# A change to a kernel

A Trainium2 kernel in Tile for eight cores. Each change is traced through the code before it is run; then its result is given, and at the end why.

## The inputs

From the reference program:

~~~python
D_MODEL = 1024
BATCH = 1
SEQ = 512
DEPTH = 1
N_HEADS = 8
HEAD_DIM = 64
ATTN_WIDTH = N_HEADS * HEAD_DIM
IDX_HEADS = 4
IDX_DIM = 64
TOPK_MAX = 256
Q_BLOCK = 128
POOL_WINDOWS = (2, 4, 8, 16)
POOL_GROUPS = 4
POOL_GROUP_DIM = 128
POOL_WIDTH = POOL_GROUPS * POOL_GROUP_DIM
D_FF = 2816
CONV_WIDTH = 3
EPS = 1e-6
N_MOD = 6
IN_SIZES = (ATTN_WIDTH, ATTN_WIDTH, ATTN_WIDTH,
            IDX_HEADS * IDX_DIM, IDX_DIM, IDX_HEADS,
            POOL_WIDTH,
            D_MODEL, D_MODEL)
IN_TOTAL = sum(IN_SIZES)
kernel_name = "hybrid_dsa_pool_convffn_block"
_drawn_inputs = setup_float32
def setup_float32(seed: int = 0) -> dict:
    key = jax.random.key(0)
    ks = jax.random.split(key, 20)
    f = jnp.float32
    D = D_MODEL
    nrm = lambda k, shape, fan: jax.random.normal(k, shape, f) * (fan ** -0.5)
    return {
        "x": jax.random.normal(ks[0], (BATCH, SEQ, D), f),
        "c": jax.random.normal(ks[1], (BATCH, D), f),
        "w_ada": nrm(ks[2], (DEPTH, D, N_MOD * D), D) * 0.5,
        "b_ada": jax.random.normal(ks[3], (DEPTH, N_MOD * D), f) * 0.02,
        "norm1_g": 1.0 + 0.05 * jax.random.normal(ks[4], (DEPTH, D), f),
        "w_in": nrm(ks[5], (DEPTH, D, IN_TOTAL), D),
        "q_norm_g": 1.0 + 0.05 * jax.random.normal(ks[6], (DEPTH, HEAD_DIM), f),
        "k_norm_g": 1.0 + 0.05 * jax.random.normal(ks[7], (DEPTH, HEAD_DIM), f),
        "w_attn_br": nrm(ks[8], (DEPTH, ATTN_WIDTH, D), ATTN_WIDTH),
        "w_pool_grp": nrm(ks[9], (DEPTH, POOL_GROUPS, POOL_GROUP_DIM, POOL_GROUP_DIM), POOL_GROUP_DIM),
        "pool_scale": 1.0 + 0.1 * jax.random.normal(ks[10], (DEPTH, POOL_WIDTH), f),
        "w_pool_br": nrm(ks[11], (DEPTH, POOL_WIDTH, D), POOL_WIDTH),
        "w_out": nrm(ks[12], (DEPTH, D, D), D),
        "norm2_g": 1.0 + 0.05 * jax.random.normal(ks[13], (DEPTH, D), f),
        "w_up": nrm(ks[14], (DEPTH, D, 2 * D_FF), D),
        "conv_w": nrm(ks[15], (DEPTH, CONV_WIDTH, 2 * D_FF), CONV_WIDTH),
        "conv_b": jax.random.normal(ks[16], (DEPTH, 2 * D_FF), f) * 0.02,
        "w_down": nrm(ks[17], (DEPTH, D_FF, D), D_FF),
    }
def setup_float32(seed=0):
    import zlib
    import numpy as np
    out = dict(_drawn_inputs(seed))
    spreads = {}
    factors = {'norm1_g': 3.005,
     'q_norm_g': 8.0,
     'k_norm_g': 8.0,
     'pool_scale': 3.569,
     'norm2_g': 3.736,
     'conv_b': 8.0}
    for name, (base, spread) in spreads.items():
        noise = np.random.default_rng([zlib.crc32(name.encode()), seed]).standard_normal(out[name].shape)
        drawn = base * np.exp(spread * noise) if base else spread * noise
        out[name] = __import__('jax').numpy.asarray(drawn.astype(out[name].dtype))
    for name, factor in factors.items():
        out[name] = (out[name] * factor).astype(out[name].dtype)
    return out
def setup_inputs():
    return {k: jnp.asarray(v).astype(jnp.bfloat16) for k, v in setup_float32(0).items()}
~~~

## The kernel

This version passes the check below. Parts that the changes do not touch are left out, as marked.

~~~python
import ml_dtypes
import numpy as np
import concourse.bass as bass
import concourse.tile as tile
from concourse import mybir
BF = mybir.dt.bfloat16
F32 = mybir.dt.float32
I16 = mybir.dt.int16
I32 = mybir.dt.int32
A = mybir.AluOpType
AF = mybir.ActivationFunctionType
X = mybir.AxisListType.X
ALL = ("core_a", "core_b", "hbm")
NEG = -1e30
MASKED = -1e37
TAKEN = -(2.0**126)
HUGE = 3e38
STEPS = (343.0, 49.0, 7.0, 1.0)
SPAN = 2401.0
EPS = 1e-6
def input_shard_spec():
    return {
        "x": (None, ALL, None),
        "c": (None, ALL),
        "w_ada": (None, ALL, None),
        "w_attn_br": (None, None, ALL),
        "w_pool_br": (None, None, ALL),
    }
def _constants():
    eye = np.eye(128, dtype=np.float32)
    p = np.arange(128)
    ident = np.concatenate([eye, eye[:, :64] + eye[:, 64:]], 1)
    negi = np.where(eye[:, :64] + eye[:, 64:] > 0, NEG, 0.0)
    base = np.concatenate([ident, negi], 1)
    eye2 = ident[:, 128:192]
    later = np.concatenate([p[:, None] <= p[None, :], np.ones((128, 384))], 1)
    search = np.concatenate([np.tile(eye2, (1, 2)), -1024 * eye2, TAKEN * eye2, later], 1)
    sel = np.zeros((8, 128, 32), np.float32)
    for r in range(8):
        top = p < 64
        many = 64 * r + p % 64 >= 128
        sel[r, :, 0] = np.where(top, -1e-37, 1e-37)
        sel[r, :, 1] = many
        sel[r, :, 2] = np.where(many, TAKEN / 2, HUGE)
        sel[r, :, 3] = 1
        j = [np.where(top, 1, 2), np.where(top, 3, 4), np.where(top, 5, 6)]
        for c in range(3):
            sel[r, :, 4 + c] = j[c] * STEPS[0] + 0.5 - 2
            sel[r, :, 8 + c] = 256 if c == 2 else 384
            for i in range(3):
                sel[r, :, 12 + 4 * i + c] = j[c] * (STEPS[i + 1] - STEPS[i])
        sel[r, :, 7] = 1 - 2
        sel[r, :, 24:32] = np.arange(8)
    band = np.zeros((8, 128, 272), np.float32)
    for r in range(8):
        w = 2 << (r // 2)
        s, t = p[:, None], p[None, :]
        inside = (t >= s) & (t - s < w)
        band[r, :, 0:128] = inside / np.minimum(t + 1, w) - eye
        band[r, :, 128:256] = inside / w - eye
        e = np.arange(16)[None, :]
        band[r, :, 256:272] = (e + 128 - s < w) / w
    key = np.arange(512)
    causal = np.zeros((8, 64, 1024), np.float32)
    for r in range(8):
        late = key[None, :] > (64 * r + np.arange(64))[:, None]
# ... lines 67 to 74 left out
    return (
        base.astype(bf), band.astype(bf), causal.astype(bf), aug.astype(bf),
        np.tile(eye2, (1, 2)).astype(np.float32), search.astype(bf), sel,
    )
def kernel(tc: tile.TileContext, ins: dict, outs: list) -> None:
    nc = tc.nc
    V, S, T, P = nc.vector, nc.scalar, nc.tensor, nc.gpsimd
# ... lines 82 to 85 left out
    with tc.sbuf_pool(name="sb", bufs=1) as sb, tc.psum_pool(name="ps", bufs=1) as pp, tc.manual_schedule():
        def sbt(shape, dt, name, tag=None):
            return sb.tile(shape, dt, name=name, tag=tag or name)
        def bank(i, name, shape=(128, 512), dt=F32):
            return pp.tile(list(shape), dt, name=name, tag=f"bank{i}")
        def load(dst, src):
            nc.sync.dma_start(out=dst, in_=src)
        zero = sbt([128, 512], BF, "zero")
# ... lines 94 to 97 left out
        ct = sbt([128, 1], BF, "ct")
        load(ct[:], ins["c"].rearrange("o p -> p o"))
        wa = sbt([128, 6144], BF, "wa")
        wad = ins["w_ada"][0]
        load(wa[:, 0:2048], wad[:, 0:2048])
        xo = sbt([64, 1024], BF, "xo")
        S.dma_start(out=xo[:], in_=ins["x"][0])
        cb = sbt([128, 256], BF, "cb")
        load(cb[:], base_d[:, :])
        ident, i2, negi = cb[:, 0:128], cb[:, 128:192], cb[:, 192:256]
        veca = sbt([56, 128], BF, "veca")
        def rows(name):
            return ins[name].rearrange("o (k p) -> (o k) p", p=128)
        S.dma_start(out=veca[0:8, :], in_=rows("norm1_g"))
        S.dma_start(out=veca[8:56, :], in_=rows("b_ada"))
        w_in = ins["w_in"][0].rearrange("(k p) n -> p k n", p=128)
        widx = sbt([128, 8, 324], BF, "widx")
        load(widx[:], w_in[:, :, 1536:1860])
        pid = nc.sync.partition_id()
        causal = sbt([64, 1024], BF, "causal")
        load(causal[:], causal_d[bass.ds(pid, 1), :, :].rearrange("o p f -> (o p) f"))
        i2f = sbt([128, 128], F32, "i2f")
        load(i2f[:], i2f_d[:, :])
        wq = sbt([128, 8, 256], BF, "wq")
        gqk = sbt([64, 2], BF, "gqk")
# ... lines 123 to 125 left out
        csr = sbt([128, 768], BF, "csr")
        i2b, cntz, takz, later = csr[:, 0:128], csr[0:64, 128:192], csr[0:64, 192:256], csr[:, 256:768]
        csl = sbt([128, 32], F32, "csl")
        wg = sbt([128, 8, 256], BF, "wg")
# ... lines 130 to 135 left out
        wup = sbt([128, 8, 704], BF, "wup")
        wout = sbt([128, 8, 1024], BF, "wout")
        w_down = ins["w_down"][0].rearrange("(r q) n -> q r n", r=8)
        wd = [sbt([128, 8, 1024], BF, f"wd{j}") for j in range(2)]
        def gate(dst):
            P.memset(dst, 0.0)
        def load_heads():
            for i, off in enumerate((0, 512, 1024, 1860)):
                load(wq[:, :, 64 * i : 64 * i + 64], w_in[:, :, bass.ds(pid * 64 + off, 64)])
            load(csr[:], search_d[:, :])
            load(csl[:], sel_d[bass.ds(pid, 1), :, :].rearrange("o p f -> (o p) f"))
            load(gqk[:, 0:1], ins["q_norm_g"].rearrange("o p -> p o"))
            load(gqk[:, 1:2], ins["k_norm_g"].rearrange("o p -> p o"))
            aug = aug_d[bass.ds(pid, 1), :, :].rearrange("o p f -> (o p) f")
            load(qT[64:66, :], aug[:, 0:512])
            load(kT[64:66, :], aug[:, 512:1024])
            load(band[:], band_d[bass.ds(pid, 1), :, :].rearrange("o p f -> (o p) f"))
        def load_branches():
            load(vecb[0:8, :], rows("norm2_g"))
            load(vecb[8:12, :], rows("pool_scale"))
            load(cvv[0:2, :], ins["conv_b"].rearrange("o (h n) -> (o h) n", h=2)[:, bass.ds(pid * 352, 352)])
            cwd = ins["conv_w"][0].rearrange("j (h n) -> j h n", h=2)
            for j in range(3):
                load(cvv[2 + 2 * j : 4 + 2 * j, :], cwd[j, :, bass.ds(pid * 352, 352)])
            for i, off in enumerate((2372, 3396)):
                load(wg[:, :, 128 * i : 128 * i + 128], w_in[:, :, bass.ds(pid * 128 + off, 128)])
            load(wgrp[:], ins["w_pool_grp"][0].rearrange("g c d -> c g d"))
            load(wpb[:], ins["w_pool_br"][0].rearrange("(g d) n -> d g n", d=128))
            load(wa[:, 2048:6144], wad[:, 2048:6144])
            for h in range(2):
                load(wbr[64 * h : 64 * h + 64, :, :], ins["w_attn_br"][0].rearrange("(r d) n -> d r n", d=64))
            for h in range(2):
                load(xh[64 * h : 64 * h + 64, :], ins["x"][0, :, 512 * h : 512 * h + 512])
            w_up = ins["w_up"][0].rearrange("(k p) n -> p k n", p=128)
            for h in range(2):
                load(wup[:, :, 352 * h : 352 * h + 352], w_up[:, :, bass.ds(pid * 352 + 2816 * h, 352)])
            load(wout[:], ins["w_out"][0].rearrange("(k p) n -> p k n", p=128))
        def load_down(j, parts):
            n = 128 if j < 2 else 96
            for c in parts:
                load(wd[j][0:n, 2 * c : 2 * c + 2, :], w_down[128 * j : 128 * j + n, 2 * c : 2 * c + 2, :])
        mg1 = sbt([128, 8, 16], F32, "mg1")
        mg2 = sbt([128, 8, 32], F32, "mg2")
        hT = sbt([128, 8, 8, 64], BF, "hT")
        kiT = sbt([128, 8, 2, 64], BF, "kiT")
        pooled = sbt([64, 8, 512], BF, "pooled")
        mk = sbt([64, 8, 512], BF, "mk")
        oall = sbt([128, 8, 256], BF, "oall")
        mT = sbt([128, 8, 64], BF, "mT")
        h2T = [sbt([128, 8, 256], BF, f"h2T{i}") for i in range(2)]
        actA = [sbt([128, 8, 64], BF, f"actA{j}") for j in range(3)]
        fall = [sbt([128, 8, 256], BF, f"fall{j}") for j in range(2)]
        shared = [mg1, mg2, hT, kiT, pooled, mk, oall, mT, *h2T, *actA, *fall]
        G = [list(range(8))]
        with tc.collective(replica_groups=G, shared_outs=[t[:] for t in shared], sems=17) as cc:
            sems = list(cc.sems)
            warm_count = [0]
            def warm(b, n):
                warm_count[0] += 1
                t = bank(b, f"warm{warm_count[0]}")
                for _ in range(n):
                    T.matmul(t[:], lhsT=zero[:, 0:128], rhs=zero[:], start=True, stop=True)
            def send(dst, src, pattern="R p f -> S p R f"):
                s = sems.pop(0)
                return dst, s, cc.remote_dma_broadcast_einops(dst, src, remote_sem=s, repeat=pattern)
            def send_all(dst, src):
                s = sems.pop(0)
                return dst, s, cc.remote_dma_broadcast_einops(dst, src, remote_sem=s, rearrange="R p S f -> S p R f")
            def recv(handle):
                dst, s, inc = handle
                cc.wait_inc(s, inc, acquire=[dst])
# ... lines 207 to 212 left out
            def mod_partials(ps, first, n):
                for t in range(n):
                    for h in range(2):
                        T.matmul(
                            ps[:, t : t + 1], lhsT=wa[:, 128 * (first + t) : 128 * (first + t) + 128],
                            rhs=scp[:, h : h + 1], start=h == 0, stop=h == 1,
                        )
# ... lines 220 to 222 left out
            V.tensor_copy(mp1[:], psm[:])
            x_mg1 = send(mg1[:], mp1[:])
            gate(wq[0:1, 0, 0:1])
            load_heads()
            qb = sbt([128, 2, 2, 128], BF, "qb")
            P.memset(qb[:], 0.0)
            junk = sbt([128, 1024], BF, "junk")
            ss = sbt([64, 1], F32, "ss")
            S.activation(junk[0:64, :], xo[:], AF.Square, accum_out=ss[:])
            mhalf = sbt([128, 8], F32, "mhalf")
            V.memset(mhalf[:], -0.5)
            ms = sbt([64, 1], F32, "ms")
            V.tensor_scalar(out=ms[:], in0=ss[:], scalar1=1.0 / 1024, scalar2=EPS, op0=A.mult, op1=A.add)
            rstd = sbt([64, 1], F32, "rstd")
            P.tensor_tensor(out=rstd[:], in0=ms[:], in1=mhalf[0:64, 0:1], op=A.pow)
            recv(x_mg1)
            i2w = sbt([128, 4, 128], F32, "i2w")
            for i, step in enumerate(STEPS):
                P.tensor_scalar(out=i2w[:, i, :], in0=i2f[:], scalar1=step, scalar2=0.0, op0=A.mult, op1=A.add)
            dg = sbt([64, 2, 64], BF, "dg")
            V.tensor_scalar(out=dg[:, 0, :], in0=ident[0:64, 0:64], scalar1=rstd[:], scalar2=None, op0=A.mult)
            V.scalar_tensor_tensor(
                out=dg[:, 1, :], in0=ident[0:64, 0:64], scalar=rstd[:], in1=dg[:, 0, :], op0=A.mult, op1=A.subtract
            )
            psv = bank(2, "psv", (128, 56), BF)
            T.transpose(psv[:], veca[:], ident[0:56, 0:56])
            vt = sbt([128, 56], F32, "vt")
            S.copy(vt[:], psv[:])
            psx = bank(1, "psx")
            for k in range(8):
                for h in range(2):
# ... lines 254 to 286 left out
            def rows_of(src, k):
                return src[k // 4][:, 64 * (k % 4) : 64 * (k % 4) + 64]
# ... lines 289 to 291 left out
            def index_keys(which):
                for n in which:
                    src, k = parts[n]
                    for g in range(2):
                        T.matmul(
                            psk[64 * g : 64 * g + 64, :], lhsT=widx[:, k, 256:320], rhs=rows_of(src, k),
                            start=n == 0, stop=n == 15,
                        )
# ... lines 300 to 320 left out
            V.tensor_tensor(out=kp[:, 1, :], in0=psk[:], in1=kp[:, 0, :], op=A.subtract)
            x_ki = send(kiT[:].rearrange("p r h t -> p r (h t)"), kp[:].rearrange("p h t -> p (h t)"))
            x_h = [
                send(hT[:, 4 * i : 4 * i + 4, :, :], hhi[i][:].rearrange("p (k t) -> p k t", k=4), "R p k t -> S p k R t")
                for i in range(2)
            ]
            warm(7, 8)
            for g in range(2):
                rs = slice(64 * g, 64 * g + 64)
                for m in range(2):
                    S.copy(qb[rs, 0, m, rs], psi[m][rs, :])
                    V.tensor_tensor(out=qb[rs, 1, m, rs], in0=psi[m][rs, :], in1=qb[rs, 0, m, rs], op=A.subtract)
            wp = sbt([128, 2], F32, "wp")
            for g in range(2):
                rs = slice(64 * g, 64 * g + 64)
                V.tensor_copy(wp[rs, :], psw[rs, :].rearrange("p (j g) -> p j g", g=2)[:, :, g])
            recv(x_ki)
            for x in x_h:
                recv(x)
            gate(vecb[0:1, 0:1])
            load_branches()
            psl = [bank((5, 1)[j], f"psl{j}") for j in range(2)]
            for j in range(2):
                for n, (qh, kh) in enumerate(((0, 0), (1, 0), (0, 1))):
                    T.matmul(psl[j][:], lhsT=qb[:, qh, j, :], rhs=kiT[:, :, kh, :], start=n == 0, stop=n == 2)
            s0 = sbt([128, 512], F32, "s0")
            r1 = sbt([128, 512], F32, "r1")
            V.tensor_scalar(out=s0[:], in0=psl[0][:], scalar1=0.0, scalar2=wp[:, 0:1], op0=A.max, op1=A.mult)
            S.activation(r1[:], psl[1][:], AF.Relu)
            V.scalar_tensor_tensor(out=s0[:], in0=r1[:], scalar=wp[:, 1:2], in1=s0[:], op0=A.mult, op1=A.add)
            psq = {}
            ssq = sbt([128, 4, 2], F32, "ssq")
            vu = sbt([128, 4, 128], BF, "vu")
            qk = sbt([128, 4, 128], BF, "qk")
            def project(i):
                if i % 2 == 0:
                    psq[i // 2] = bank((0, 1)[i // 2], f"psq{i // 2}")
                p, o = psq[i // 2], 256 * (i % 2)
                for k in range(8):
                    T.matmul(
                        p[:, o : o + 256], lhsT=hT[:, k, 2 * i : 2 * i + 2, :].rearrange("p r t -> p (r t)"),
                        rhs=wq[:, k, :], start=k == 0, stop=k == 7,
                    )
            def squares(i):
                p, o = psq[i // 2], 256 * (i % 2)
                for j in range(2):
                    S.activation(
                        junk[:, 0:64], p[:, o + 64 * j : o + 64 * j + 64], AF.Square, accum_out=ssq[:, i, j : j + 1]
                    )
            def values(j):
                S.copy(
                    vu[:, 2 * j : 2 * j + 2, :], psq[j][:].rearrange("p (i c) -> p i c", i=2)[:, :, 128:256]
                )
            rq = sbt([128, 8], F32, "rq")
            rq2 = sbt([128, 8], F32, "rq2")
            def root():
                P.tensor_scalar(
                    out=rq[:], in0=ssq[:].rearrange("p i j -> p (i j)"), scalar1=1.0 / 64, scalar2=EPS,
                    op0=A.mult, op1=A.add,
                )
                P.tensor_tensor(out=rq2[:], in0=rq[:], in1=mhalf[:], op=A.pow)
            plo = sbt([64, 512], BF, "plo")
            x_pool = []
            def pool():
                psp = bank(3, "psp", (64, 512))
                for i in range(4):
                    T.matmul(
                        psp[:, 128 * i : 128 * i + 128], lhsT=vu[:, i, 64:128],
                        rhs=band[:, 0:128] if i == 0 else band[:, 128:256], start=True, stop=i == 0,
                    )
                    if i:
                        T.matmul(
                            psp[:, 128 * i : 128 * i + 16], lhsT=vu[:, i - 1, 64:128], rhs=band[:, 256:272],
                            start=False, stop=True,
                        )
                S.copy(plo[:], psp[:])
                x_pool.append(send(pooled[:], plo[:]))
            gq32 = sbt([64, 2], F32, "gq32")
            S.activation(gq32[:, 0:1], gqk[:, 0:1], AF.Copy, scale=0.125)
            S.copy(gq32[:, 1:2], gqk[:, 1:2])
            pst = []
            def normalise(i):
                p = psq[i // 2]
                for j in range(2):
                    o = 256 * (i % 2) + 64 * j
                    S.activation(
                        qk[:, i, 64 * j : 64 * j + 64], p[:, o : o + 64], AF.Copy,
                        scale=rq2[:, 2 * i + j : 2 * i + j + 1],
                    )
                if not pst:
                    pst.append(bank(3, "pst", (64, 2, 512), BF))
                for j in range(2):
                    T.transpose(pst[0][:, j, 128 * i : 128 * i + 128], qk[:, i, 64 * j : 64 * j + 64], ident)
            def heads(j):
                S.activation((qT, kT)[j][0:64, :], pst[0][:, j, :], AF.Copy, scale=gq32[:, j : j + 1])
            vt2 = sbt([128, 12], F32, "vt2")
            vt3 = sbt([128, 3, 8], F32, "vt3")
            def vectors():
                psv2 = bank(3, "psv2", (128, 12), BF)
                T.transpose(psv2[:], vecb[:], ident[0:12, 0:12])
                S.copy(vt2[:], psv2[:])
                psv3 = bank(3, "psv3", (128, 3, 8), BF)
                for j in range(3):
                    n = 128 if j < 2 else 96
                    T.transpose(psv3[0:n, j, :], cvv[:, 128 * j : 128 * j + n], ident[0:8, 0:8])
                for j in range(3):
                    n = 128 if j < 2 else 96
                    S.copy(vt3[0:n, j, :], psv3[0:n, j, :])
            tg = sbt([128, 2, 512], F32, "tg")
            psg = {}
            def gates(j, half):
                if half == 0:
                    psg[j] = bank(7, f"psg{j}")
                for k in range(4 * half, 4 * half + 4):
                    T.matmul(
                        psg[j][:], lhsT=wg[:, k, 128 * j : 128 * j + 128], rhs=hT[:, k, :, :],
                        start=k == 0, stop=k == 7,
                    )
                if half:
                    S.activation(tg[:, j, :], psg[j][:], AF.Tanh, scale=0.5)
            wgT = sbt([128, 4, 128], BF, "wgT")
            wps = sbt([128, 4, 128], BF, "wps")
            def groups():
                psgt = bank(3, "psgt", (128, 4, 128), BF)
                for g in range(4):
                    T.transpose(psgt[:, g, :], wgrp[:, g, :], ident)
                S.copy(wgT[:], psgt[:])
                for g in range(4):
                    P.tensor_scalar(
                        out=wps[:, g, :], in0=wpb[:, g, :], scalar1=vt2[:, 8 + g : 9 + g], scalar2=0.0,
                        op0=A.mult, op1=A.add,
                    )
            weff = sbt([64, 8, 128], BF, "weff")
            def pool_weights(b):
                pse = bank(3, f"pse{b}", (64, 4, 128))
                for r in range(4):
                    g, h = (4 * b + r) // 2, r % 2
                    T.matmul(
                        pse[:, r, :], lhsT=wgT[:, g, 64 * h : 64 * h + 64], rhs=wps[:, g, :], start=True, stop=True
                    )
                S.copy(weff[:, 4 * b : 4 * b + 4, :], pse[:])
            psm2 = []
            mp2 = sbt([128, 32], F32, "mp2")
            def rest_of_mod(q):
                if not psm2:
                    psm2.append(bank(3, "psm2", (128, 32)))
                mod_partials(psm2[0][:, 8 * q : 8 * q + 8], 16 + 8 * q, 8)
                if q == 3:
                    S.copy(mp2[:], psm2[0][:])
            project(0)
            am = sbt([128, 1], F32, "am")
            V.tensor_reduce(out=am[:], in_=s0[:], op=A.max, axis=X, apply_absolute_value=True)
            pss = bank(6, "pss")
            T.matmul(pss[:], lhsT=i2b[0:64, :], rhs=causal[:, 0:512], start=True, stop=False)
            T.matmul(pss[:], lhsT=i2f[:], rhs=s0[:], start=False, stop=True)
            pn = bank(2, "pn", (128, 8))
            T.matmul(pn[:, 0:1], lhsT=i2f[:], rhs=am[:], start=True, stop=True)
            squares(0)
            project(1)
            sbf = sbt([128, 512], BF, "sbf", tag="x1b")
            S.copy(sbf[:], pss[:])
            scr = sbt([128, 4, 512], BF, "scr", tag="grow")
            ja, jb, z, zsel = scr[:, 0, :], scr[:, 1, :], scr[0:64, 2, :], scr[0:64, 3, :]
            sg = sbt([128, 1], F32, "sg")
            S.activation(ja[:], pss[:], AF.Sign, bias=csl[:, 0:1], accum_out=sg[:])
            bound = sbt([128, 1], BF, "bound")
            V.tensor_copy(bound[:], pn[:, 0:1])
            kb = sbt([128, 1], F32, "kb")
            V.tensor_copy(kb[:], bound[:].bitcast(I16))
            p1 = sbt([128, 1], F32, "p1")
            V.tensor_scalar(out=p1[:], in0=kb[:], scalar1=2.0, scalar2=3.0 - SPAN, op0=A.mult, op1=A.add)
            p2 = sbt([128, 4], F32, "p2")
            V.tensor_scalar(out=p2[:], in0=csl[:, 4:8], scalar1=kb[:], scalar2=None, op0=A.subtract)
            flip = sbt([128, 512], I16, "flip", tag="mg")
            key = sbt([128, 512], I16, "key", tag="h2")
            V.tensor_scalar(
                out=flip[:], in0=sbf[:].bitcast(I16), scalar1=0.0, scalar2=32767.0, op0=A.is_lt, op1=A.mult
            )
            V.tensor_tensor(out=key[:], in0=flip[:], in1=sbf[:].bitcast(I16), op=A.bitwise_xor)
            e0 = sbt([128, 1], F32, "e0")
            V.tensor_scalar(out=e0[:], in0=sg[:], scalar1=-256.0, scalar2=None, op0=A.is_ge)
            T.matmul(pn[:, 1:2], lhsT=i2f[:], rhs=e0[:], start=True, stop=True)
            V.tensor_scalar(out=z[:], in0=key[0:64, :], scalar1=0.0, scalar2=None, op0=A.is_equal)
            t4 = [sbt([128, 4], F32, f"t4{i}") for i in range(4)]
            ep = sbt([128, 1], F32, "ep")
            V.tensor_scalar(out=ep[:], in0=pn[:, 1:2], scalar1=1.5, scalar2=p1[:], op0=A.is_ge, op1=A.mult)
            V.tensor_scalar(out=t4[0][:], in0=p2[:], scalar1=ep[:], scalar2=None, op0=A.add)
            nz = sbt([64, 2], F32, "nz")
            rz = sbt([64, 1], F32, "rz")
            zT = sbt([128, 4, 64], BF, "zT")
            zs = sbt([64, 512], BF, "zs", tag="finb2")
            work0 = sbt([64, 512], F32, "work0", tag="x1")
            work1 = sbt([64, 512], F32, "work1", tag="r1")
            psz, psr = [], []
            def zeros1():
                psz.append(bank(4, "psz", (128, 4, 64), BF))
                for j in range(4):
                    T.transpose(psz[0][:, j, :], z[:, 128 * j : 128 * j + 128], ident[0:64, 0:64])
                S.copy(zT[:], psz[0][:])
            def zeros2():
                psr.append(bank(5, "psr", (64, 512)))
                for j in range(4):
                    T.matmul(
                        psr[0][:, 128 * j : 512], lhsT=zT[:, j, :], rhs=later[:, 0 : 512 - 128 * j],
                        start=j == 0, stop=False,
                    )
                T.matmul(psr[0][:], lhsT=cntz, rhs=z[:], start=False, stop=True)
            def zeros3():
                S.activation(zs[:], psr[0][:], AF.Sign, bias=rz[:], scale=-1.0)
                S.activation(zsel[:], zs[:], AF.Relu, scale=-TAKEN)
                P.tensor_tensor(out=work1[:], in0=work0[:], in1=zsel[:], op=A.subtract)
            gaps = [
                [lambda: squares(1), lambda: values(0), zeros1, lambda: project(2)],
                [lambda: squares(2), zeros2, lambda: project(3)],
                [lambda: squares(3), lambda: values(1), root, lambda: gates(0, 0)],
                [zeros3, pool, lambda: gates(0, 1)],
            ]
            for i in range(4):
                acc = sbt([128, 3], F32, f"acc{i}")
                ind = sbt([128, 3], F32, f"ind{i}")
                S.activation(ja[:], key[:], AF.Sign, bias=t4[i][:, 2:3], scale=-1.0, accum_out=acc[:, 2:3])
                for c in range(2):
                    V.tensor_scalar(
                        out=jb[:], in0=key[:], scalar1=t4[i][:, c : c + 1], scalar2=None, op0=A.is_le, op1=A.add,
                        accum_out=acc[:, c : c + 1],
                    )
                if i == 0:
                    V.tensor_scalar(
                        out=nz[:, 0:1], in0=pn[0:64, 1:2], scalar1=1.0, scalar2=csl[0:64, 1:2],
                        op0=A.not_equal, op1=A.mult,
                    )
                    V.tensor_scalar(out=nz[:, 1:2], in0=nz[:, 0:1], scalar1=-1.0, scalar2=None, op0=A.mult)
                    V.tensor_scalar(
                        out=rz[:], in0=sg[0:64, :], scalar1=-0.5, scalar2=-128.0 - 1023.5, op0=A.mult, op1=A.add
                    )
                if i < 3:
                    pre = sbt([128, 4], F32, f"pre{i}")
                    V.tensor_tensor(out=pre[:], in0=t4[i][:], in1=csl[:, 12 + 4 * i : 16 + 4 * i], op=A.add)
                V.tensor_tensor(out=ind[:], in0=acc[:], in1=csl[:, 8:11], op=A.is_le)
                if i == 0:
                    S.copy(work0[:], pss[0:64, :])
                for step in gaps[i]:
                    step()
                for c in range(3):
                    T.matmul(
                        pn[:, 2 + i : 3 + i], lhsT=i2w[:, i, :], rhs=ind[:, c : c + 1], start=c == 0, stop=c == 2
                    )
                if i < 3:
                    V.tensor_tensor(
                        out=t4[i + 1][:], in0=pre[:], in1=pn[:, 2 + i : 3 + i].to_broadcast([128, 4]), op=A.add
                    )
            hi = sbt([64, 1], F32, "hi")
            V.scalar_tensor_tensor(
                out=hi[:], in0=pn[0:64, 5:6], scalar=t4[3][0:64, 3:4], in1=nz[:, 0:1], op0=A.add, op1=A.mult
            )
            above = sbt([64, 512], BF, "above", tag="finb")
            ch = sbt([64, 1], F32, "ch")
            V.tensor_scalar(
                out=above[:], in0=key[0:64, :], scalar1=hi[:], scalar2=None, op0=A.is_gt, op1=A.add, accum_out=ch[:]
            )
            work = sbt([64, 512], F32, "work")
            V.scalar_tensor_tensor(
                out=work[:], in0=above[:], scalar=TAKEN, in1=work1[:], op0=A.mult, op1=A.add
            )
            more = sbt([64, 4], F32, "more")
            V.tensor_scalar(
# ... lines 587 to 597 left out
            V.match_replace(work[:], m8[:], work[:], TAKEN)
            T.matmul(pn[0:1, 6:7], lhsT=more[:, 2:3], rhs=csl[0:64, 3:4], start=True, stop=True)
            flag = sbt([1, 1], I32, "flag")
            S.copy(flag[:], pn[0:1, 6:7])
            wide = nc.values_load(flag[:], engines=[mybir.EngineType.DVE], min_val=0, max_val=64)
            with tc.If(wide > 0):
                for i in range(16):
                    src = work0 if i == 0 else work
                    V.max(m8[:], src[:])
                    V.match_replace(work[:], m8[:], src[:], TAKEN)
            mask = sbt([64, 512], BF, "mask")
            V.scalar_tensor_tensor(
                out=mask[:], in0=work[:], scalar=csl[0:64, 2:3], in1=causal[:, 512:1024], op0=A.is_gt, op1=A.max
            )
            x_mk = send(mk[:], mask[:])
            for i in range(4):
                normalise(i)
            for j in range(2):
                heads(j)
            vectors()
            groups()
            for half in range(2):
                gates(1, half)
            S.activation(tiny[:], tiny[:], AF.Exp)
            pssc = [bank(b, f"pssc{i}") for i, b in enumerate((4, 5, 0, 1))]
            for i in range(4):
                w = 128 * (i + 1)
                T.matmul(pssc[i][:, 0:w], lhsT=qT[:, 128 * i : 128 * i + 128], rhs=kT[:, 0:w], start=True, stop=False)
            recv(x_mk)
            gate(wd[0][0:1, 0, 0:1])
            load_down(0, range(4))
            for i in (3, 2, 1, 0):
                w = 128 * (i + 1)
                for h in range(2):
                    T.matmul(
                        pssc[i][64 * h : 64 * h + 64, 0:w], lhsT=negi[0:64, :], rhs=mk[:, 2 * i + h, 0:w],
                        start=False, stop=True,
                    )
            warm(3, 3)
            pexp = sbt([128, 4, 512], BF, "pexp")
            nmax = sbt([128, 4], F32, "nmax")
            rsum = sbt([128, 4], F32, "rsum")
            rinv = sbt([128, 4], F32, "rinv")
            dgr = sbt([128, 4, 128], BF, "dgr")
            pT = sbt([128, 4, 4, 128], BF, "pT")
            pso = bank(2, "pso", (128, 256))
            ob = sbt([128, 256], BF, "ob")
            for i in (3, 2, 1, 0):
                w = 128 * (i + 1)
                V.tensor_reduce(out=nmax[:, i : i + 1], in_=pssc[i][:, 0:w], op=A.max, axis=X, negate=True)
                S.activation(
                    pexp[:, i, 0:w], pssc[i][:, 0:w], AF.Exp, bias=nmax[:, i : i + 1],
# ... lines 650 to 652 left out
            for i in (3, 2, 1, 0):
# ... lines 654 to 656 left out
                for j in range(i + 1):
                    T.matmul(
                        pspt[:, j, :], lhsT=pexp[:, i, 128 * j : 128 * j + 128], rhs=dgr[:, i, :], start=True, stop=True
                    )
                if i % 2:
                    V.tensor_copy(pT[:, i, 0 : i + 1, :], pspt[:, 0 : i + 1, :])
                else:
                    S.copy(pT[:, i, 0 : i + 1, :], pspt[:, 0 : i + 1, :])
                rs = slice(64 * (i // 2), 64 * (i // 2) + 64)
                for j in range(i + 1):
                    T.matmul(
                        pso[rs, 128 * (i % 2) : 128 * (i % 2) + 128],
                        lhsT=vu[:, j, 0:64], rhs=pT[:, i, j, :], start=j == 0, stop=j == i,
                    )
                if i % 2 == 0:
                    if i:
                        S.copy(ob[rs, :], pso[rs, :])
                    else:
                        V.tensor_copy(ob[rs, :], pso[rs, :])
                    x_o.append(send(oall[rs], ob[rs, :]))
            S.activation(tiny[:], tiny[:], AF.Silu)
            for q in range(4):
                rest_of_mod(q)
            x_mg2 = send(mg2[:], mp2[:])
            for b in range(2):
                pool_weights(b)
            recv(x_pool[0])
            psyp = bank(7, "psyp")
            for r in range(8):
                T.matmul(psyp[:], lhsT=weff[:, r, :], rhs=pooled[:, r, :], start=r == 0, stop=r == 7)
            yp = sbt([128, 512], F32, "yp")
            V.scalar_tensor_tensor(out=yp[:], in0=tg[:, 1, :], scalar=1.0, in1=psyp[:], op0=A.add, op1=A.mult)
            recv(x_mg2)
            mod2 = sbt([128, 32], F32, "mod2")
            V.tensor_reduce(out=mod2[:], in_=mg2[:].rearrange("p r t -> p t r"), op=A.add, axis=X)
            V.tensor_tensor(out=mod2[:], in0=mod2[:], in1=vt[:, 24:56], op=A.add)
            b2 = mod2[:, 8:16]
            a2 = sbt([128, 8], F32, "a2")
            V.scalar_tensor_tensor(
                out=a2[:], in0=mod2[:, 16:24], scalar=1.0, in1=vt2[:, 0:8], op0=A.add, op1=A.mult
# ... lines 697 to 701 left out
            def gate_rows(j):
                psgr = bank((3, 7)[j], f"psgr{j}")
                for h in range(2):
                    for k in range(4):
                        T.matmul(
                            psgr[64 * h : 64 * h + 64, 128 * k : 128 * k + 128],
                            lhsT=gb[:, j, 4 * h + k : 4 * h + k + 1].to_broadcast([128, 64]),
                            rhs=ident, start=True, stop=True,
                        )
                S.copy(grow[:, j, :], psgr[:])
# ... lines 712 to 719 left out
                for r in range(8):
                    T.matmul(
                        psy[:], lhsT=wbr[64 * h : 64 * h + 64, r, :], rhs=oall[64 * h : 64 * h + 64, r, :],
                        start=r == 0, stop=r == 7,
                    )
                cs = slice(256 * h, 256 * h + 256)
                V.scalar_tensor_tensor(
                    out=mt[:, cs], in0=tg[:, 0, cs], scalar=1.0, in1=psy[:], op0=A.add, op1=A.mult
                )
                V.tensor_tensor(out=mg[:, cs], in0=mt[:, cs], in1=yp[:, cs], op=A.add)
            x_m = send_all(mT[:], mg[:].rearrange("p (s t) -> p s t", s=8))
            warm(6, 6)
            recv(x_m)
            gate(wd[1][0:1, 0, 0:1])
            load_down(1, range(3))
            pso2 = bank(0, "pso2")
            for k in range(8):
                for h in range(2):
                    T.matmul(
                        pso2[64 * h : 64 * h + 64, :], lhsT=mT[:, k, :], rhs=wout[:, k, 512 * h : 512 * h + 512],
                        start=k == 0, stop=k == 7,
                    )
            warm(6, 6)
            x1 = sbt([128, 512], F32, "x1")
            x1b = sbt([128, 512], BF, "x1b")
            xg = sbt([128, 512], F32, "xg", tag="s0")
            ss2 = sbt([128, 2], F32, "ss2")
            for c in range(2):
                cs = slice(256 * c, 256 * c + 256)
# ... lines 749 to 752 left out
            for c in range(2):
                T.matmul(pss2[:], lhsT=i2f[:], rhs=ss2[:, c : c + 1], start=c == 0, stop=c == 1)
            ms2 = sbt([128, 1], F32, "ms2")
            V.tensor_scalar(out=ms2[:], in0=pss2[:], scalar1=1.0 / 1024, scalar2=EPS, op0=A.mult, op1=A.add)
# ... lines 757 to 763 left out
            for h in range(2):
                psh = bank((2, 3)[h], f"psh{h}", (128, 4, 64))
                for k in range(4):
                    T.matmul(
                        psh[:, k, :], lhsT=x1b[64 * h : 64 * h + 64, 128 * k : 128 * k + 128],
                        rhs=dg2[64 * h : 64 * h + 64, :], start=True, stop=True,
                    )
                for k in range(4):
                    kk = 4 * h + k
                    if k % 2:
                        V.tensor_scalar(
                            out=h2[:, kk, :], in0=psh[:, k, :], scalar1=a2[:, kk : kk + 1],
                            scalar2=b2[:, kk : kk + 1], op0=A.mult, op1=A.add,
                        )
                    else:
                        S.activation(
                            h2[:, kk, :], psh[:, k, :], AF.Identity, scale=a2[:, kk : kk + 1],
                            bias=b2[:, kk : kk + 1],
                        )
                x_h2.append(send(h2T[h][:], h2[:, 4 * h : 4 * h + 4, :].rearrange("p k t -> p (k t)")))
            for x in x_h2:
                recv(x)
            wd.append(sbt([128, 8, 1024], BF, "wd2", tag="wout"))
            gate(wd[1][0:1, 6, 0:1])
            load_down(1, range(3, 4))
            load_down(2, range(4))
            P.tensor_tensor(out=x1[:], in0=xg[:], in1=xh[:], op=A.add)
            warm(2, 10)
            psu = {}
            order = [(j, h) for j in range(3) for h in range(2)]
            for b, jh in zip((0, 4, 5, 6, 7, 1), order):
                psu[jh] = bank(b, f"psu{jh[0]}{jh[1]}")
            def up(jh, half):
                j, h = jh
                n = 128 if j < 2 else 96
                c0 = 352 * h + 128 * j
                for k in range(4):
                    kk = 4 * half + k
                    T.matmul(
                        psu[jh][0:n, :], lhsT=wup[:, kk, c0 : c0 + n], rhs=h2T[half][:, :, 64 * k : 64 * k + 64],
                        start=kk == 0, stop=kk == 7,
                    )
# ... lines 806 to 828 left out
            def down(j):
                n = 128 if j < 2 else 96
                for r in range(8):
                    for h in range(2):
                        T.matmul(
                            psd[64 * h : 64 * h + 64, :], lhsT=actA[j][0:n, r, :],
                            rhs=wd[j][0:n, r, 512 * h : 512 * h + 512],
                            start=(j == 0 and r == 0), stop=(j == 2 and r == 7),
                        )
# ... lines 838 to 847 left out
            for c in range(2):
                cs = slice(256 * c, 256 * c + 256)
                V.tensor_tensor(out=fin[:, cs], in0=grow[:, 1, cs], in1=psd[:, cs], op=A.mult)
                V.tensor_tensor(out=finb[:, c, :], in0=fin[:, cs], in1=x1[:, cs], op=A.add)
                x_f.append(send(fall[c][:], finb[:, c, :]))
            od = out[0].rearrange("(r t) (h c f) -> h c t r f", t=64, h=2, c=2)
            for c in range(2):
# ... lines 855 to 858 left out
~~~

## The check

Each version is built for the chip and then run in the instruction-level simulator with its race detector on. The run must end, and the outputs must be finite and agree with the reference within bounds. A version can fail by a data race, a semaphore race, a deadlock, NaN or inf, wrong values, a read of memory that it has not written, or a refusal by the build. The simulator fills memory that was never written with NaN and refuses most reads of bytes that still belong to an earlier tile. Tile gives a tile its slot at its first write; tiles of one tag take their slots in the order in which the code first writes them, while other ready work may be reordered; a deadlock over slots is found when the kernel is built.

## Change 1, to the kernel above

~~~diff
--- before.py
+++ after.py
@@ -15,8 +15,8 @@
 MASKED = -1e37
 TAKEN = -(2.0**126)
 HUGE = 3e38
-STEPS = (343.0, 49.0, 7.0, 1.0)
-SPAN = 2401.0
+STEPS = (336.0, 48.0, 7.0, 1.0)
+SPAN = 2352.0
 EPS = 1e-6
 def input_shard_spec():
     return {
@@ -45,11 +45,11 @@
         sel[r, :, 3] = 1
         j = [np.where(top, 1, 2), np.where(top, 3, 4), np.where(top, 5, 6)]
         for c in range(3):
-            sel[r, :, 4 + c] = j[c] * STEPS[0] + 0.5 - 2
+            sel[r, :, 4 + c] = j[c] * STEPS[0] + 0.5 - 4
             sel[r, :, 8 + c] = 256 if c == 2 else 384
             for i in range(3):
                 sel[r, :, 12 + 4 * i + c] = j[c] * (STEPS[i + 1] - STEPS[i])
-        sel[r, :, 7] = 1 - 2
+        sel[r, :, 7] = 1 - 4
         sel[r, :, 24:32] = np.arange(8)
     band = np.zeros((8, 128, 272), np.float32)
     for r in range(8):
@@ -169,7 +169,6 @@
             w_up = ins["w_up"][0].rearrange("(k p) n -> p k n", p=128)
             for h in range(2):
                 load(wup[:, :, 352 * h : 352 * h + 352], w_up[:, :, bass.ds(pid * 352 + 2816 * h, 352)])
-            load(wout[:], ins["w_out"][0].rearrange("(k p) n -> p k n", p=128))
         def load_down(j, parts):
             n = 128 if j < 2 else 96
             for c in parts:
@@ -236,7 +235,7 @@
             rstd = sbt([64, 1], F32, "rstd")
             P.tensor_tensor(out=rstd[:], in0=ms[:], in1=mhalf[0:64, 0:1], op=A.pow)
             recv(x_mg1)
-            i2w = sbt([128, 4, 128], F32, "i2w")
+            i2w = sbt([128, 4, 128], BF, "i2w")
             for i, step in enumerate(STEPS):
                 P.tensor_scalar(out=i2w[:, i, :], in0=i2f[:], scalar1=step, scalar2=0.0, op0=A.mult, op1=A.add)
             dg = sbt([64, 2, 64], BF, "dg")
@@ -339,6 +338,7 @@
                 recv(x)
             gate(vecb[0:1, 0:1])
             load_branches()
+            load_down(0, range(4))
             psl = [bank((5, 1)[j], f"psl{j}") for j in range(2)]
             for j in range(2):
                 for n, (qh, kh) in enumerate(((0, 0), (1, 0), (0, 1))):
@@ -352,11 +352,11 @@
             ssq = sbt([128, 4, 2], F32, "ssq")
             vu = sbt([128, 4, 128], BF, "vu")
             qk = sbt([128, 4, 128], BF, "qk")
-            def project(i):
-                if i % 2 == 0:
+            def project(i, half):
+                if i % 2 == 0 and half == 0:
                     psq[i // 2] = bank((0, 1)[i // 2], f"psq{i // 2}")
                 p, o = psq[i // 2], 256 * (i % 2)
-                for k in range(8):
+                for k in range(4 * half, 4 * half + 4):
                     T.matmul(
                         p[:, o : o + 256], lhsT=hT[:, k, 2 * i : 2 * i + 2, :].rearrange("p r t -> p (r t)"),
                         rhs=wq[:, k, :], start=k == 0, stop=k == 7,
@@ -382,7 +382,7 @@
             plo = sbt([64, 512], BF, "plo")
             x_pool = []
             def pool():
-                psp = bank(3, "psp", (64, 512))
+                psp = bank(4, "psp", (64, 512))
                 for i in range(4):
                     T.matmul(
                         psp[:, 128 * i : 128 * i + 128], lhsT=vu[:, i, 64:128],
@@ -467,28 +467,32 @@
                 mod_partials(psm2[0][:, 8 * q : 8 * q + 8], 16 + 8 * q, 8)
                 if q == 3:
                     S.copy(mp2[:], psm2[0][:])
-            project(0)
-            am = sbt([128, 1], F32, "am")
+            for half in range(2):
+                project(0, half)
+            am = sbt([128, 1], BF, "am")
             V.tensor_reduce(out=am[:], in_=s0[:], op=A.max, axis=X, apply_absolute_value=True)
             pss = bank(6, "pss")
             T.matmul(pss[:], lhsT=i2b[0:64, :], rhs=causal[:, 0:512], start=True, stop=False)
             T.matmul(pss[:], lhsT=i2f[:], rhs=s0[:], start=False, stop=True)
             pn = bank(2, "pn", (128, 8))
-            T.matmul(pn[:, 0:1], lhsT=i2f[:], rhs=am[:], start=True, stop=True)
+            T.matmul(pn[:, 0:1], lhsT=i2b, rhs=am[:], start=True, stop=True)
             squares(0)
-            project(1)
+            for half in range(2):
+                project(1, half)
+            project(2, 0)
             sbf = sbt([128, 512], BF, "sbf", tag="x1b")
             S.copy(sbf[:], pss[:])
             scr = sbt([128, 4, 512], BF, "scr", tag="grow")
             ja, jb, z, zsel = scr[:, 0, :], scr[:, 1, :], scr[0:64, 2, :], scr[0:64, 3, :]
             sg = sbt([128, 1], F32, "sg")
             S.activation(ja[:], pss[:], AF.Sign, bias=csl[:, 0:1], accum_out=sg[:])
+            squares(1)
             bound = sbt([128, 1], BF, "bound")
             V.tensor_copy(bound[:], pn[:, 0:1])
             kb = sbt([128, 1], F32, "kb")
             V.tensor_copy(kb[:], bound[:].bitcast(I16))
             p1 = sbt([128, 1], F32, "p1")
-            V.tensor_scalar(out=p1[:], in0=kb[:], scalar1=2.0, scalar2=3.0 - SPAN, op0=A.mult, op1=A.add)
+            V.tensor_scalar(out=p1[:], in0=kb[:], scalar1=2.0, scalar2=7.0 - SPAN, op0=A.mult, op1=A.add)
             p2 = sbt([128, 4], F32, "p2")
             V.tensor_scalar(out=p2[:], in0=csl[:, 4:8], scalar1=kb[:], scalar2=None, op0=A.subtract)
             flip = sbt([128, 512], I16, "flip", tag="mg")
@@ -497,9 +501,9 @@
                 out=flip[:], in0=sbf[:].bitcast(I16), scalar1=0.0, scalar2=32767.0, op0=A.is_lt, op1=A.mult
             )
             V.tensor_tensor(out=key[:], in0=flip[:], in1=sbf[:].bitcast(I16), op=A.bitwise_xor)
-            e0 = sbt([128, 1], F32, "e0")
+            e0 = sbt([128, 1], BF, "e0")
             V.tensor_scalar(out=e0[:], in0=sg[:], scalar1=-256.0, scalar2=None, op0=A.is_ge)
-            T.matmul(pn[:, 1:2], lhsT=i2f[:], rhs=e0[:], start=True, stop=True)
+            T.matmul(pn[:, 1:2], lhsT=i2b, rhs=e0[:], start=True, stop=True)
             V.tensor_scalar(out=z[:], in0=key[0:64, :], scalar1=0.0, scalar2=None, op0=A.is_equal)
             t4 = [sbt([128, 4], F32, f"t4{i}") for i in range(4)]
             ep = sbt([128, 1], F32, "ep")
@@ -530,14 +534,14 @@
                 S.activation(zsel[:], zs[:], AF.Relu, scale=-TAKEN)
                 P.tensor_tensor(out=work1[:], in0=work0[:], in1=zsel[:], op=A.subtract)
             gaps = [
-                [lambda: squares(1), lambda: values(0), zeros1, lambda: project(2)],
-                [lambda: squares(2), zeros2, lambda: project(3)],
-                [lambda: squares(3), lambda: values(1), root, lambda: gates(0, 0)],
-                [zeros3, pool, lambda: gates(0, 1)],
+                [lambda: project(2, 1), lambda: project(3, 0), lambda: project(3, 1), lambda: squares(2)],
+                [zeros1, lambda: squares(3), lambda: values(0), root, zeros2],
+                [lambda: values(1), lambda: normalise(0), lambda: gates(0, 0)],
+                [zeros3, lambda: gates(0, 1)],
             ]
             for i in range(4):
                 acc = sbt([128, 3], F32, f"acc{i}")
-                ind = sbt([128, 3], F32, f"ind{i}")
+                ind = sbt([128, 3], BF, f"ind{i}")
                 S.activation(ja[:], key[:], AF.Sign, bias=t4[i][:, 2:3], scale=-1.0, accum_out=acc[:, 2:3])
                 for c in range(2):
                     V.tensor_scalar(
@@ -569,6 +573,11 @@
                     V.tensor_tensor(
                         out=t4[i + 1][:], in0=pre[:], in1=pn[:, 2 + i : 3 + i].to_broadcast([128, 4]), op=A.add
                     )
+            pool()
+            for i in (1, 2, 3):
+                normalise(i)
+            for half in range(2):
+                gates(1, half)
             hi = sbt([64, 1], F32, "hi")
             V.scalar_tensor_tensor(
                 out=hi[:], in0=pn[0:64, 5:6], scalar=t4[3][0:64, 3:4], in1=nz[:, 0:1], op0=A.add, op1=A.mult
@@ -610,22 +619,23 @@
                 out=mask[:], in0=work[:], scalar=csl[0:64, 2:3], in1=causal[:, 512:1024], op0=A.is_gt, op1=A.max
             )
             x_mk = send(mk[:], mask[:])
-            for i in range(4):
-                normalise(i)
+            gate(wout[0:1, 0, 0:1])
+            load(wout[:], ins["w_out"][0].rearrange("(k p) n -> p k n", p=128))
             for j in range(2):
                 heads(j)
             vectors()
             groups()
-            for half in range(2):
-                gates(1, half)
+            for q in range(4):
+                rest_of_mod(q)
+            x_mg2 = send(mg2[:], mp2[:])
             S.activation(tiny[:], tiny[:], AF.Exp)
             pssc = [bank(b, f"pssc{i}") for i, b in enumerate((4, 5, 0, 1))]
             for i in range(4):
                 w = 128 * (i + 1)
                 T.matmul(pssc[i][:, 0:w], lhsT=qT[:, 128 * i : 128 * i + 128], rhs=kT[:, 0:w], start=True, stop=False)
+            for b in range(2):
+                pool_weights(b)
             recv(x_mk)
-            gate(wd[0][0:1, 0, 0:1])
-            load_down(0, range(4))
             for i in (3, 2, 1, 0):
                 w = 128 * (i + 1)
                 for h in range(2):
@@ -675,11 +685,6 @@
                         V.tensor_copy(ob[rs, :], pso[rs, :])
                     x_o.append(send(oall[rs], ob[rs, :]))
             S.activation(tiny[:], tiny[:], AF.Silu)
-            for q in range(4):
-                rest_of_mod(q)
-            x_mg2 = send(mg2[:], mp2[:])
-            for b in range(2):
-                pool_weights(b)
             recv(x_pool[0])
             psyp = bank(7, "psyp")
             for r in range(8):
@@ -731,7 +736,7 @@
             warm(6, 6)
             recv(x_m)
             gate(wd[1][0:1, 0, 0:1])
-            load_down(1, range(3))
+            load_down(1, range(4))
             pso2 = bank(0, "pso2")
             for k in range(8):
                 for h in range(2):
@@ -784,8 +789,7 @@
             for x in x_h2:
                 recv(x)
             wd.append(sbt([128, 8, 1024], BF, "wd2", tag="wout"))
-            gate(wd[1][0:1, 6, 0:1])
-            load_down(1, range(3, 4))
+            gate(wd[2][0:1, 0, 0:1])
             load_down(2, range(4))
             P.tensor_tensor(out=x1[:], in0=xg[:], in1=xh[:], op=A.add)
             warm(2, 10)
~~~

### Trace

1. The diff in order, without judgement.
- `STEPS` becomes (336, 48, 7, 1) and `SPAN` 2352. `sel` columns 4 to 6 go from `- 2` to `- 4`, and column 7 from -1 to -3.
- The `wout` load leaves `load_branches`.
- `i2w` becomes BF.
- `load_down(0, range(4))` moves to just after `load_branches()`.
- `project` takes a half (k 0..3 or 4..7), banks 0 and 1.
- `pool` moves from bank 3 to bank 4 and to after the search loop.
- `am`, `e0` and `ind` become BF, and two `pn` matmuls take `i2b` instead of `i2f`.
- `squares(1)` moves up and `p1` gets 7.0. `gaps` is rearranged; `normalise(0)` enters gap 2, and `normalise(1..3)` and `gates(1, *)` follow the loop.
- `wout` is gated and loaded after `x_mk` is sent. `rest_of_mod` and the `x_mg2` send move before the scores, and `pool_weights` before `recv(x_mk)`. The gate of `wd[0]` goes.
- `load_down(1, ...)` is done in one go, and the later gate names `wd[2]`.

2. Does the search still cover its cells? A first pass tests j = 1..6 at 336, so cells are 336 wide and 7 × 336 = 2352 = `SPAN`. The second has 7 × 48 = 336, exactly one cell. The third has 7 × 7 = 49 against 48, an overlap of one. The fourth has 7 × 1 = 7. No gap opens. `sel[r, :, 12 + 4 * i + c] = j[c] * (STEPS[i + 1] - STEPS[i])` follows the same tuple, and column 3 keeps increment zero, so `t4[3][:, 3]` is still the base.

3. Are the offsets consistent? Before, thresholds stood at -2 + 0.5 + n and `hi` at -1 + n, one apart; now -4 + 0.5 + n and -3 + n, still one apart. For positive rows, -2 + 3 = +1 above `kb` becomes -4 + 7 = +3. Both ends of the range thus gain two keys of slack.

4. Is that slack enough for a BF `am`? Each of two halves rounds by at most half a unit, and their fp32 sum is rounded again into `bound`. Relative to the old bound, the loss is about one bf16 key, at most two near a binade edge. The slack grew by two at both ends, so keys at the extremes remain inside. The window shrinks by 49 keys out of 2401, still 18 binades (128 keys each). A selection boundary so small, yet not zero, is improbable, and exact zeros have the `nz`/`zs` path.

5. Are the BF operands exact and legal? 336 = 21 × 16, 48, 7 and 1 fit eight significant bits. `ind` and `e0` are 0 or 1. The products add in PSUM as fp32, as the Trainium skill states for TensorE. `i2b` is `csr[:, 0:128]`, filled with `np.tile(eye2, (1, 2))`, the same pattern as `i2f`, and is already read by the `pss` matmul just before. Both operands of the three changed matmuls are BF: `i2b`/`am`, `i2b`/`e0`, `i2w`/`ind`. The `accum_out` tiles `acc`, `sg` and `ssq` stay F32. The one reduction with BF output is `am`, with `op=A.max`; a maximum adds nothing, so rounding happens once at the write. Whether a builder check objects to a BF maximum is not visible; this is a residual risk.

6. Does splitting `project` break an accumulation group? The order is (0,0) (0,1) (1,0) (1,1) (2,0), then in gap 0 (2,1) (3,0) (3,1). `psq[1]` is made at (2,0) only, because of `i % 2 == 0 and half == 0`. Bank 1 columns 0:256 start at k = 0 and stop at k = 7 of (2,1). The next `start` in bank 1 is (3,0), later. The matmuls between go to `pn` in bank 2. The skill's rule on two groups open in one bank with `first_mm` is not met. `psl1`, the earlier holder of bank 1, was read into `r1` beforehand.

7. Are the gap steps in data order? `squares(0)` and `squares(1)` precede the loop, `squares(2)` ends gap 0 after (3,1), and `squares(3)` precedes `root` in gap 1, so all eight columns of `ssq` exist. `zeros1` precedes `zeros2` in gap 1; `rz` and `work0` are written at i = 0, before `zeros3` in gap 3. `values(0)` and `values(1)` precede `pool`, which reads all four `vu` slices. `normalise(0)` in gap 2 reads `rq2` after `root`.

8. Banks 3, 4 and 7. `pst` takes bank 3 in gap 2 and lives until `heads`; could a bank-3 tile be written between? `pool` would have been one, but it now uses `bank(4, "psp", ...)`. Bank 4 held `psz`, drained by `S.copy(zT[:], psz[0][:])`, and `psp` is drained by `S.copy(plo[:], psp[:])` before `pssc0`. After `heads` bank 3 goes psv2, psv3, psgt, psm2, pse0, pse1, warm, each with its evacuation printed directly behind. Bank 7 holds `psg0` from gap 2 to gap 3; `psg1` starts after its Tanh. No slot waits on a reader that stands behind it.

9. Engine queues. In PE order `pool` waits for `values(1)` and `zT`, both earlier on ScalarE. In gap 2 ScalarE's `normalise(0)` waits for `rq2` on GpSimd, which waits only for `ssq`. The next threshold needs the PE matmuls after gap 2, whose transposes need `qk[:, 0]`; no path leads back. `pssc` in banks 0 and 1 waits for `psq` readers, the last being `normalise(3)`, already issued before `hi`. The wait chain is acyclic.

10. Semaphores. Each send pops one of `sems=17`; the moves change which one `x_mg2` gets, not the count, and every core runs the same order. `x_pool` still precedes `x_mk`. Each receive names its own handle, and `mp2` is written once. `rest_of_mod` reads `wa[:, 2048:6144]`, written by `load_branches`; `mg2` has no other writer. `wps`, `wgT` and `vt2` come from `groups()`/`vectors()`, before `pool_weights`.

11. Weight loads. `wd[0]` has a tag of its own and no earlier writer, so removing its gate drops only a delay; `down(0)` depends on the DMAs. `wout` is written first by the memset, then by a full-tile load overlapping it, then read by `pso2`. `load_down(1, range(4))` fills all eight r slots of `wd[1]`, so dropping `range(3, 4)` leaves no hole. `wd[2]` exists at its gate, since `wd.append` precedes it. That memset is the first write of `wd[2]` under tag "wout", after the `pso2` reads. `down(2)` reads 96 partitions, exactly what is loaded.

12. Could the sync queue stall? `load(wout)` waits for the memset after the `x_mk` send, and everything queued before it (`wa`, `wd[0]`) depends only on the earlier `wq` and `vecb` gates. The mask does not depend on any load behind `wout`.

13. Space: `i2w` halves and the other tiles keep or shrink their size. Lines left out (part of `_constants`, the `more` computation, `pspt` banks) cannot be traced; no printed line disagrees with them.

14. Weighing: no printed line gives a fault. The riskiest new access is the long-lived `pst` in bank 3 beside the moved `pool`, closed by `psp = bank(4, "psp", (64, 512))`. For numbers it is the BF `am`, closed by the widened `- 4` and `7.0`. The forecast is a pass, with a builder objection to the BF maximum or a numeric miss as the remaining risks.

Verdict before the run: it passes the check (chance of passing: 86 in 100).

### Result

The version passed the check.

## Why change 1 passed

A near version deadlocked:

~~~text
concourse.bass_interp.DeadlockException: Deadlock detected!
Tile psp_641 (needed by I-642, InstMatmult from kernel.py::387) is waiting for a slot of tag 'bank3' of pool 'ps' (bufs=1); all of that tag's slots are held by pst_612.
If the tiles on a line above must be live at the same time, raise bufs= for their tag or give some of them another tag.
Core 0, ins I-643, InstMatmult from kernel.py::387 deadlocked waiting for instruction I-642, InstMatmult from kernel.py::387 to start in instruction I-643
Core 0, ins I-644, InstMatmult from kernel.py::392 deadlocked waiting for instruction I-643, InstMatmult from kernel.py::387 to start in instruction I-644
[cut]
~~~

From that version to this one:

~~~diff
--- before.py
+++ after.py
@@ -383,5 +383,5 @@
             x_pool = []
             def pool():
-                psp = bank(3, "psp", (64, 512))
+                psp = bank(4, "psp", (64, 512))
                 for i in range(4):
                     T.matmul(
~~~

The change makes `pst` live much longer. `normalise(0)` now runs in `gaps[2]` and first writes `pst` in bank 3, but its readers, `heads(0)` and `heads(1)`, come only after `x_mk` is sent. `pool()` runs between them, right after the search loop. The pool is built with `bufs=1`, so each bank tag has one slot, and by the Tile rule a tile claims its slot at its first write, in code order within the tag.

With `psp` also on bank 3, its first matmul needs the slot that `pst` holds. `pst` can be released only after `heads`, which needs `normalise(1)` to `normalise(3)`. Those transposes stand behind `pool()` on TensorE, so they never start. The message says exactly this: `psp_641` waits for a slot of `bank3`, "held by pst_612".

The line `psp = bank(4, "psp", (64, 512))` breaks the cycle. Bank 4's earlier tile, `psz`, is last read by `S.copy(zT[:], psz[0][:])` in `zeros1`, in `gaps[1]`, and `psp` itself is drained by `S.copy(plo[:], psp[:])` before `pssc0` takes bank 4.

In the kernel before the change bank 3 was safe: `pool` ran in the last gap and all four `normalise` calls came later, so `psp` was drained before `pst` was written.

On a chip. No chip run of this version is shown, and a pass in the simulator leaves that open.

The trace in hindsight. The forecast was right. Step 8 decided it: it asked whether a bank-3 tile is written while `pst` lives and closed that on the `bank(4, ...)` line, with `psz` drained first.

Step 2's counts hold: 7 × 336 = 2352, 7 × 48 = 336, 7 × 7 = 49 and 7 × 1 = 7. Step 3 is false where it calls the thresholds and `hi` "one apart": -2 + 0.5 and -1 differ by 0.5, as do -4 + 0.5 and -3. The distance is the same before and after, so the step's conclusion stands. Step 8 is false where it gives each listed bank-3 tile an evacuation: the tile in `warm` is never read. It needs none, so nothing waits on it beyond its own matmuls.

The pass settles step 5's doubt about a builder check on the BF maximum. Of step 4's estimate of the range it shows only that the outputs for these inputs stayed within bounds. Step 13 names the left-out lines; step 4's "improbable" was a guess.

To carry over. When a change starts a PSUM tile earlier but leaves its last reader late, list every tile of the same `bufs=1` tag first written in between, and check that neither its first write nor an instruction that waits for that write stands, on its engine's queue, ahead of this last reader or of an instruction that this last reader needs.
